# A change to a kernel

A Trainium2 kernel in Tile. Each change is traced through the code before it is run; then its result is given, and at the end why.

## The inputs

From the reference program:

~~~python
D_MODEL = 1024
BATCH = 1
SEQ = 512
DEPTH = 2
GRID_W = 64
CTX_LEN = 256
HEAD_DIM = 64
ROPE_BASE = 10000.0
EPS = 1e-6
NEG_INF = -1e30
Q_BLOCK = 128
MLA_HEADS = 8
MLA_NOPE = 64
MLA_ROPE = 32
MLA_V = 64
MLA_Q_RANK = 256
MLA_KV_RANK = 128
MLA_IN = MLA_Q_RANK + MLA_KV_RANK + MLA_ROPE
NA_HEADS = 8
NA_KR_MAX = 8
NA_KC = 16
NA_CB = 16
NA_KB = 2 * NA_KC
SWA_HEADS = 16
SWA_KV_HEADS = 2
SWA_WINDOW = 128
SWA_BLOCK = 128
D_FF = (-(-8 * D_MODEL // 3) + 255) // 256 * 256
EVEN_IN = MLA_IN + 3 * NA_HEADS * HEAD_DIM
EVEN_OUT = MLA_HEADS * MLA_V + NA_HEADS * HEAD_DIM
ODD_IN = (SWA_HEADS + 2 * SWA_KV_HEADS) * HEAD_DIM
ODD_OUT = SWA_HEADS * HEAD_DIM
N_EVEN = (DEPTH + 1) // 2
N_ODD = DEPTH // 2
kernel_name = 'hybrid_mla_natten_swa_dit'
_drawn_inputs = setup_inputs
def setup_inputs(seed: int = 0) -> dict:
    key = jax.random.key(seed)
    ks = jax.random.split(key, 20)
    nrm = jax.random.normal
    f32 = jnp.float32
    return {
        'x': nrm(ks[0], (BATCH, SEQ, D_MODEL), f32),
        'c': nrm(ks[1], (BATCH, D_MODEL), f32),
        'ctx': nrm(ks[2], (BATCH, CTX_LEN, D_MODEL), f32),
        'c_ctx': nrm(ks[3], (D_MODEL,), f32),
        'mod_w': nrm(ks[4], (DEPTH, D_MODEL, 6 * D_MODEL), f32) * (0.5 * D_MODEL ** -0.5),
        'mod_b': nrm(ks[5], (DEPTH, 6 * D_MODEL), f32) * 0.02,
        'even_w_in': nrm(ks[6], (N_EVEN, D_MODEL, EVEN_IN), f32) * D_MODEL ** -0.5,
        'mla_q_norm': 1.0 + 0.02 * nrm(ks[7], (N_EVEN, MLA_Q_RANK), f32),
        'mla_kv_norm': 1.0 + 0.02 * nrm(ks[8], (N_EVEN, MLA_KV_RANK), f32),
        'mla_w_q_up': nrm(ks[9], (N_EVEN, MLA_Q_RANK, MLA_HEADS * (MLA_NOPE + MLA_ROPE)), f32) * MLA_Q_RANK ** -0.5,
        'mla_w_uk': nrm(ks[10], (N_EVEN, MLA_HEADS, MLA_KV_RANK, MLA_NOPE), f32) * MLA_NOPE ** -0.5,
        'mla_w_uv': nrm(ks[11], (N_EVEN, MLA_HEADS, MLA_KV_RANK, MLA_V), f32) * MLA_KV_RANK ** -0.5,
        'na_rel_bias': 0.2 * nrm(ks[12], (N_EVEN, NA_HEADS, 2 * NA_KR_MAX - 1, 2 * NA_KC - 1), f32),
        'even_w_out': nrm(ks[13], (N_EVEN, EVEN_OUT, D_MODEL), f32) * EVEN_OUT ** -0.5,
        'odd_w_in': nrm(ks[14], (N_ODD, D_MODEL, ODD_IN), f32) * D_MODEL ** -0.5,
        'swa_sinks': nrm(ks[15], (N_ODD, SWA_HEADS), f32),
        'odd_w_out': nrm(ks[16], (N_ODD, ODD_OUT, D_MODEL), f32) * ODD_OUT ** -0.5,
        'ffn_w_gate_up': nrm(ks[17], (DEPTH, D_MODEL, 2 * D_FF), f32) * D_MODEL ** -0.5,
        'ffn_w_down': nrm(ks[18], (DEPTH, D_FF, D_MODEL), f32) * D_FF ** -0.5,
        'final_norm': 1.0 + 0.02 * nrm(ks[19], (D_MODEL,), f32),
    }
def setup_inputs(seed=0):
    import zlib
    import numpy as np
    out = dict(_drawn_inputs(seed))
    spreads = {}
    factors = {'mla_q_norm': 8.0,
     'mla_kv_norm': 8.0,
     'na_rel_bias': 8.0,
     'swa_sinks': 28.791,
     'final_norm': 8.108}
    for name, (base, spread) in spreads.items():
        noise = np.random.default_rng([zlib.crc32(name.encode()), seed]).standard_normal(out[name].shape)
        drawn = base * np.exp(spread * noise) if base else spread * noise
        out[name] = jnp.asarray(drawn.astype(out[name].dtype))
    for name, factor in factors.items():
        out[name] = (out[name] * factor).astype(out[name].dtype)
    return out
~~~

## The kernel

This version passes the check below. Parts that the changes do not touch are left out, as marked.

~~~python
from collections import deque
from contextlib import ExitStack, contextmanager
import numpy as np
import concourse.bass as bass
from concourse import mybir
from concourse._compat import with_exitstack
F32 = mybir.dt.float32
F32R = mybir.dt.float32r
AF = mybir.ActivationFunctionType
ALU = mybir.AluOpType
P = 128
D = 1024
KT = D // P
NL = 512
NX = 256
NT = NL + NX
GW = 64
NBLK = 4
EPS = 1e-6
BIG = -1e30
NFF = 22
DIRECT = (2, 3)
FIRST_STEPS = (5, 10), (6, 12)
CHUNKS = ((0, 4), (4, 4), (8, 4), (12, 4), (16, 4), (20, 2)), ((0, 3), (3, 3), (6, 4), (10, 4), (14, 4), (18, 4))
MLA_SCALE = 96.0 ** -0.5
LOWEST = -3.0e38
LATS = slice(0, NL)
CTXS = slice(NL, NT)
HT = NT // 2
TOK1, TOK2 = slice(0, HT), slice(HT, NT)
BUFS = dict(b=24, part=4, st=12, wr=3, wh=3, wl=3, p=8, ph=4, pl=4, sm=10, nb=2)
SIZES = dict(b=3072, st=3072, p=3072, nb=3072, wr=4096, wh=4096, wl=4096, ph=2048, pl=2048, sm=96)
PBUFS = dict(s=3, t=2, o=1, d=2)
LAG = 1
EV = "dr"
QF = 0
LQ, EACH = 50, 0
NR = "nb"
PE_MODS = ((0, 1), (0, 0), (0, 4), (0, 5))
# ... lines 40 to 48 stand in the diff
RK, RQ, RL, SQ = (2, 0), (0, 0), (0, 0), 1
PT = (("p", "p", "p", "wr"), ("p", "p", "p", "wr"), ("p",))
COPY = ("vva", "vvva", "vva")
L3 = 50
SCHED = dict(schedule_with_timeline_sim=True)
TURN = ("ttd", "ttd", "td")
LOWER = 150
LOE = {(0, 2, 0): None, (0, 2, 1): None, (0, 5, 0): None, (0, 5, 1): 1, (1, 2, 0): None, (1, 2, 1): None, (1, 5, 0): None, (1, 5, 1): None}
# ... lines 57 to 63 stand in the diff
HB = 8
NEAR = (((0, 0, 256), (256, NL, NX)), ((256, 128, 192), (448, 64, 64), (0, NL, NX)),
        ((256, 256, 192), (448, 192, 64), (0, NL, NX)), ((0, 256, 512),))
NEAR_TILES = ((0, 1, 4, 5), (4, 5, 1, 6), (4, 5, 2, 7), (2, 3, 4, 5))
def pieces(c):
    cut = [(slice(max(c.start, x.start), min(c.stop, x.stop)), v) for v, x in enumerate((LATS, CTXS))]
    return [(x, v) for x, v in cut if x.start < x.stop]
def span(n):
    return max(0, n - 1), min(NBLK, n + 2)
@with_exitstack
def hybrid_kernel(ctx: ExitStack, tc, I, out):
    nc = tc.nc
    sb = ctx.enter_context(tc.tile_pool(name="sb"))
    ps = ctx.enter_context(tc.tile_pool(name="ps", bufs=1, space=bass.MemoryType.PSUM))
    dr = ctx.enter_context(tc.tile_pool(name="dr", bufs=1, space=bass.MemoryType.DRAM))
    count = [0]
    def T(tag, shape, dt=F32):
        count[0] += 1
        if tag not in SIZES:
            return sb.tile(shape, dt, tag=tag, name=f"{tag}_{count[0]}", bufs=BUFS.get(tag, 1))
        n = int(np.prod(shape[1:]))
        t = sb.tile([P, SIZES[tag] // (2 if dt == mybir.dt.bfloat16 else 4)], dt, tag=tag, name=f"{tag}_{count[0]}",
                    bufs=BUFS[tag])[: shape[0], :n]
        if len(shape) == 3:
            t = t.rearrange("p (a b) -> p a b", a=shape[1])
        return t
    def B(dt=F32, tag="b"):
        return T(tag, [P, NT], dt)
    def PS(tag):
        count[0] += 1
        return ps.tile([P, 512], F32, tag=tag, name=f"ps{tag}_{count[0]}", bufs=PBUFS[tag])
    ring = [0]
    def PG():
        ring[0] += 1
        return PS("stsdtsd"[ring[0] % 7])
    V, S, G, PE = nc.vector, nc.scalar, nc.gpsimd, nc.tensor
    def dma(o, i, eng=None):
        return (eng or nc.sync).dma_start(f(o), f(i))
    def f(ap):
        return ap.bitcast(F32) if ap.dtype == F32R else ap
    silu, marks = [], {}
    def behind(ins, *before):
        for x in before:
            tc.add_manual_dep(ins.ins, x.ins.name, mybir.DependencyInfo(mybir.DependencyClass.NoSync,
                              mybir.DependencyReason.DATA), reason="products in one run")
        return ins
    def in_turn(*ins):
        for a, b in zip(ins, ins[1:]):
            behind(b, a)
    def const(name, shape, dt=F32, eng=None):
        t = T(name if dt is F32 else "nb", shape, F32)
        dma(t, I[name], eng)
        if dt is F32:
            return t
        r = T(name + "_r", shape, dt)
        marks["cast"] = behind(S.copy(r, t), *silu)
        return r
    cond_col, pick = T("cond_col", [P, KT, 32]), T("pick", [P, 2])
    dma(cond_col, I["cond_col"])
    cond = T("cond", [P, 2, D])
    X = [B() for _ in range(KT)]
    for k in range(KT):
        load = dma(X[k][:, LATS], I["xc"][k, :, LATS], (nc.sync, S)[k % 2])
    silu.append(behind(S.activation(cond_col, cond_col, AF.Silu), load))
    ident_r = const("ident", [P, P], F32R, G)
    ident_cast = marks["cast"]
    dma(pick, I["pick"], G)
    modb = const("modb", [P, 96], eng=G)
    def load_cond(v, load, use):
        behind(dma(cond[:, v, :], I["cond"][v].partition_broadcast(P)), load)
        behind(S.activation(cond[:, v, :], cond[:, v, :], AF.Silu), use)
    ident = f(ident_r)
    eps = T("eps", [P, 1])
    V.memset(eps, EPS)
    ones = T("ones", [P, P])
    V.memset(ones, 1.0)
    zeros = T("zeros", [P, 1])
# ... lines 141 to 154 stand in the diff
                        w = two[:, k // 2 - 2] if k > 3 else T("nb", [P, 512])
                    else:
                        w = T("st", [P, 512]) if comp == 1 else T(("ph", "pl")[k // 2 % 2], [P, 512])
# ... lines 158 to 164 stand in the diff
            for v in range(2):
                r = MOD[l, comp, v][:, 2 * c : 2 * c + 2]
                at = l * 48 + comp * 8 + 2 * c
                V.scalar_tensor_tensor(r, d[:, :4].rearrange("p (m x) -> p m x", x=2)[:, :, v], one,
                                       modb[:, at : at + 2], op0=ALU.add, op1=ALU.add)
                for m in range(2):
                    MOD[l, comp, v, 2 * c + m] = r[:, m : m + 1]
            yield
    def mod_tile(l, comp, m, vecs):
        at, ts, one = l * 48 + comp * 8 + m, {}, float(comp in (1, 4))
        if late:
            w = late[0]()
            G.dma_start(w, I["mod_w"][at])
            for v in vecs:
                if (l, comp, v) not in MOD:
                    MOD[l, comp, v] = T(f"mod{l}{comp}{v}", [P, 8])
                    first[l, comp, v] = m
                V.tensor_tensor_reduce(out=T("p", [P, D], mybir.dt.bfloat16), in0=w, in1=cond[:, v, :], op0=ALU.mult, op1=ALU.add,
                                       scale=1.0, scalar=0.0, accum_out=MOD[l, comp, v][:, m : m + 1])
                if m == KT - 1:
                    a = first.get((l, comp, v), 0)
                    t = MOD[l, comp, v][:, a:]
                    V.scalar_tensor_tensor(t, t, one, modb[:, at + a - m : at + 1], op0=ALU.add, op1=ALU.add)
                    for k in range(a, KT):
                        MOD[l, comp, v, k] = MOD[l, comp, v][:, k : k + 1]
            yield
            return
        for v in vecs:
            if m == 0:
                MOD[l, comp, v] = T(f"mod{l}{comp}{v}", [P, 8])
            ts[v] = MOD[l, comp, v][:, m : m + 1]
            first[l, comp, v] = m + 1
        if dense[0]:
            rs, ws = [], []
            for i in range(2):
                w, c = T(("ph", "pl")[i], [P, 512]), slice(512 * i, 512 * i + 512)
                dma(w, I["mod_w"][at, :, c])
                if 0 in vecs:
                    junk = T("p", [P, 512], mybir.dt.bfloat16)
                    behind(V.tensor_tensor_reduce(out=junk, in0=w, in1=cond[:, 0, c], op0=ALU.mult, op1=ALU.add, scale=1.0,
                                                  scalar=ts[0] if i else 0.0, accum_out=ts[0]), *started)
                ws.append(w)
            if 0 in vecs:
                V.scalar_tensor_tensor(ts[0], ts[0], one, modb[:, at : at + 1], op0=ALU.add, op1=ALU.add)
                MOD[l, comp, 0, m] = ts[0]
                yield
            if 1 in vecs:
                tile[0] += 1
                by_dve = TURN1[tile[0] % len(TURN1)] if tile[0] < MANY else 0
                for i, w in enumerate(ws):
                    c = slice(512 * i, 512 * i + 512)
                    if by_dve:
                        V.tensor_tensor_reduce(out=T("p", [P, 512], mybir.dt.bfloat16), in0=w, in1=cond[:, 1, c], op0=ALU.mult,
                                               op1=ALU.add, scale=1.0, scalar=ts[1] if i else 0.0, accum_out=ts[1])
                        continue
                    rs.append(T("part", [P, 1]))
                    G.tensor_tensor(w, w, cond[:, 1, c], op=ALU.mult)
                    S.activation(w, w, AF.Identity, accum_out=rs[i])
                if rs:
                    V.tensor_tensor(ts[1], rs[0], rs[1], op=ALU.add)
                V.scalar_tensor_tensor(ts[1], ts[1], one, modb[:, at : at + 1], op0=ALU.add, op1=ALU.add)
                MOD[l, comp, 1, m] = ts[1]
                yield
            return
        w = T("wr", [P, D])
        dma(w, I["mod_w"][at])
        for v, t in ts.items():
            junk = T("pl", [P, D], mybir.dt.bfloat16)
            V.tensor_tensor_reduce(out=junk, in0=w, in1=cond[:, v, :], op0=ALU.mult, op1=ALU.add, scale=1.0, scalar=0.0,
                                   accum_out=t)
            V.scalar_tensor_tensor(t, t, one, modb[:, at : at + 1], op0=ALU.add, op1=ALU.add)
            MOD[l, comp, v, m] = t
            yield
    def component(l, comp):
        if (l, comp) in PE_MODS:
            yield from mods_pe(l, comp, PG if dense[0] else PQ)
            return
# ... lines 242 to 248 stand in the diff
        for comp in (2, 4, 3, 5):
            for m in range(KT):
                yield from mod_tile(1, comp, m, (0,))
    mods = all_mods()
    def bg(n=1):
        for _ in range(n):
            next(mods, None)
    def mod(*which):
        while which not in MOD:
            bg()
        return MOD[which]
    def load_w(src, kt, m, eng=None, tag=None, after=()):
        r = T("wr", [P, kt * m])
        dma(r, src)
        h, lo = (B(F32R, tag)[:, : kt * m] if tag else T(x, [P, kt * m], F32R) for x in ("wh", "wl"))
        behind(S.copy(h, r), *after[:1])
        behind((G if eng else V).tensor_tensor(lo, r, f(h), op=ALU.subtract), *after[1:])
        return tuple(x.rearrange("p (k m) -> p k m", k=kt) for x in (h, lo))
    def mm3(outs, w, mov, first=True, last=True):
        wh, wl = w
        n = len(mov)
        begin = None
        for o, c in outs:
            for k, (mh, ml) in enumerate(mov):
                ins = PE.matmul(o, wh[:, k], mh[:, c], start=first and k == 0, stop=False)
                begin = begin or ins
                PE.matmul(o, wh[:, k], ml[:, c], start=False, stop=False)
                PE.matmul(o, wl[:, k], mh[:, c], start=False, stop=last and k == n - 1)
        return begin
    def banks(cols, get, rows=P):
        return [(get()[:rows, : c.stop - c.start], c) for c in cols]
    def PQ():
        return PS("d")
    outs = [0, None]
    def PO():
        if PBUFS["o"] > 1:
            return PS("o")[:, :NX]
        outs[0] += 1
        return outs[1][:, HALVES[outs[0] % 2]]
    def split(src, eng=None, dst=None):
        p, n = src.shape
        h, lo = dst or (B(F32R), B(F32R))
        marks["cast"] = S.copy(h[:p, :n], src)
        marks["split"] = (eng or V).tensor_tensor(lo[:p, :n], src, f(h[:p, :n]), op=ALU.subtract)
        return h, lo
    def spread(o, col):
        return PE.transpose(o, col, ident)
    def square_sum(acc, src, c, tag="p", eng=None):
        n = c.stop - c.start
        t = B(tag=tag)
        marks["square"] = S.activation(t[:, :n], src[:, c], AF.Square)
        if acc is None:
            return t
        marks["add"] = (eng or V).tensor_tensor(acc[:, :n], acc[:, :n], t[:, :n], op=ALU.add)
        return acc
    def rstd(acc, nfeat, c, r, get=PQ, tag="p"):
        n, accs = c.stop - c.start, [x for x in acc if x is not None] if type(acc) is list else [acc]
        m, d = n // P, get()
        col = T("sm", [P, 6, 2]).rearrange("p a b -> p (a b)")[:, :m]
        for j, a in enumerate(accs):
            for i in range(m):
                x = PE.matmul(d[:, i : i + 1], a[:, i * P : (i + 1) * P], ones[:, :1], start=i + j == 0,
                              stop=j == len(accs) - 1, skip_group_check=True)
                marks["sum"] = behind(x, *([marks["sum"]] if i + j else []))
        marks["root"] = S.activation(col, d[:, :m], AF.Sqrt, bias=eps, scale=1.0 / nfeat)
        marks["diag"] = V.reciprocal(col, col)
        for i in range(0, n, 512):
            w = min(512, n - i)
            d = get() if r is not None else PS("o")
            for j in range(0, w, P):
                at = (i + j) // P
                marks["spread"] = spread(d[:, j : j + P], col[:, at : at + 1].to_broadcast([P, P]))
            if r is None:
                return d
            S.copy(r[:, c.start + i : c.start + i + w], d[:, :w])
    class Columns:
        def __init__(self, bank, start):
            self.bank, self.start = bank, start
        def __getitem__(self, at):
            return self.bank[:, at[1].start - self.start : at[1].stop - self.start]
    def rms(srcs, c, r, get=PQ, tag="p"):
# ... lines 330 to 332 left out
        rstd(acc, P * len(srcs), c, r, get, tag)
    def modulate(dst, src, k, r, l, comp, v, c, eng=None, after=()):
# ... lines 335 to 340 left out
    class Norm:
        def __init__(self, src, use, eng=None, order=range(KT), two=None):
            self.src, self.use, self.eng, self.acc, self.order, self.two, self.marks = src, use, eng, None, order, two, {}
        def add(self, k, c):
            if c is self.two:
                self.acc = self.acc if k else [None] * 4
                i = (k > 3) + (k > 5) + (k > 6)
                self.acc[i] = square_sum(self.acc[i], self.src[k], c, eng=(G, V)[min(i, 1)])
# ... lines 349 to 358 left out
    def modulated(src, l, comp, eng=None, two=None):
# ... lines 360 to 365 left out
    def rope(dst, src, tabs, swap, scale=1.0, tag="b", eng=None):
# ... lines 367 to 370 left out
        eng = eng or G
# ... lines 372 to 374 left out
    def finish_pair(po, dn, nq):
        rc = T("sm", [P, 6, 2])
        V.reciprocal(rc[:, :nq], dn[:, :nq])
        for q0, n in ((0, 4), (4, 2))[: 1 if nq == 4 else 2]:
            c, d, wide = slice(q0 * P, (q0 + n) * P), PS("t"), T("pl", [P, 512])
            S.copy(wide[:, : n * P].rearrange("p (q s x) -> p q s x", s=2, x=64),
                   rc[:, q0 : q0 + n].unsqueeze(3).to_broadcast([P, n, 2, 64]))
            for i in range(n):
                spread(d[:, i * P : (i + 1) * P], wide[:, i * P : (i + 1) * P])
# ... lines 384 to 400 left out
    def units_of(lanes):
        size = lambda unit: sum(len(qs) for _, _, qs in unit)
        full, rest = [[] for _ in lanes], []
        for i, (_, blocks, qs) in enumerate(lanes):
# ... lines 405 to 413 left out
            elif rest and size(rest[-1] + cur) <= 4:
# ... lines 415 to 450 left out
    def latent_lane(h, qs, blocks):
        sc = PS("s")
        for i, n in enumerate(qs):
            h.scores(sc[:, i * NX : (i + 1) * NX], n, CTXS)
        for i, n in enumerate(qs):
# ... lines 456 to 461 left out
            take(p, slice(w, w + NX), sc[:, i * NX : (i + 1) * NX], zeros.to_broadcast([P, NX]), h.start, h.mx(n))
            take(p, slice(0, w), s, h.bias(n), h.mx(n), h.mx(n))
            exps(p, slice(0, w + NX), h.mx(n), h.dn(n))
# ... lines 465 to 479 left out
    def context_lane(h, qs, blocks):
        sc, p = PS("s"), B(tag="p")
        for i, n in enumerate(qs):
            c = slice(i * NX, (i + 1) * NX)
            h.scores(sc[:, c], n, CTXS)
            take(p, c, sc[:, c], zeros.to_broadcast([P, NX]), -LOWEST, h.mx(n))
            exps(p, c, h.mx(n), h.dn(n))
            for j in range(2):
                blocks[n, 4 + j] = p[:, i * NX + j * P : i * NX + (j + 1) * P]
        yield True
    def job(lanes, use, then=None):
        all_blocks = [{} for _ in lanes]
        for (h, qs), blocks in zip(lanes, all_blocks):
            yield from (context_lane if qs[0] > 3 else latent_lane if h.reach else near_lane)(h, qs, blocks)
        yield False
        o = PO()
        yield from weighted(o, [(h.v, blocks, qs) for (h, qs), blocks in zip(lanes, all_blocks)])
        use(o)
        if then:
            beside(then)
    def pair_jobs(hs, po, ctx_q, then):
        for qs in (((4, 5),) if ctx_q else ()) + ((0, 1), (2, 3)):
            c = slice(qs[0] * P, qs[0] * P + NX)
# ... lines 503 to 527 left out
        while side_work and (gen is None or gen in side_work):
            step()
    rate, len_jobs = [(0, 0)], [1]
    def attend(jobs, lag=LAG):
        todo = deque()
        outs[1] = PS("o") if PBUFS["o"] == 1 else None
        for j in jobs:
# ... lines 535 to 540 left out
            for x in pattern:
# ... lines 542 to 544 left out
                elif x == "f":
                    front = front and next(j)
                elif back:
# ... lines 548 to 561 left out
    def put_q(ts, scale, hi=None, lo=None, after=()):
        def use(src, c):
            for side, t in enumerate(ts):
                r, x = slice(64 * side, 64 * side + 64), slice(64 - 64 * side, 128 - 64 * side)
                if scale is None:
                    behind((hi or S.copy)(t[r, c], src[r]), *after)
                    (lo or G).tensor_tensor(t[x, c], src[r], f(t[r, c]), op=ALU.subtract)
# ... lines 569 to 601 left out
    def project(src, use, cols=(LATS, CTXS), m=P, every=2, eng=None, w=None, get=PQ):
        w = w or load_w(src, KT, m, eng)
        for c in cols:
            o, _ = banks([c], get, m)[0]
# ... lines 606 to 612 left out
    def keys_of(v, side, mixed=None):
        def get(kt):
            t, i = (v, kt) if kt < 6 else (mixed, kt - 6)
            return t[:, i * P + 64 * side : i * P + 64 * side + 64]
        return get
# ... lines 618 to 643 left out
    def chunk(comp, c):
        o, ins = PM(), []
        for k in range(KT):
            if k % 2 == 0:
                w = T("st", [P, 512]) if comp == 1 else T(("ph", "pl")[k // 2 % 2], [P, 512])
                fetch(w, I["mod_wp"][PE_MODS.index((0, comp)), c, k // 2])
            g = slice(32 * (k % 4), 32 * (k % 4) + 32)
            ins.append(PE.matmul(o[g, :NX], cond_col[:, k], w[:, NX * (k % 2) : NX * (k % 2) + NX], start=k < 4, stop=k > 3))
        run(ins[0], ins[-1])
        return o
    def chunk_put(comp, c, o):
        t, d = T("p", [P, NX]), PM()
        marks["sums"] = S.copy(t, o[:, :NX])
# ... lines 657 to 665 left out
    def load_start(k):
        w = T("wr", [P, 512])
        load = fetch(w, I["w_start"][k])
        if k < 6:
            t = T(("wh", "wl")[k % 2], [P, 1024], F32R)
# ... lines 671 to 688 left out
    for comp in (0, 1):
# ... lines 690 to 705 left out
    for c in range(4):
# ... lines 707 to 732 left out
        if c == 1:
            for k in range(KT):
                fetch(X[k][:, CTXS], I["xc"][k, :, CTXS])
# ... lines 736 to 753 left out
    def beside(gen):
        side_work.append(gen)
        return gen
    def nb_tiles(h):
        ts = [T("nb", [P, NT]) for i in range(2)]
        for i in range(2):
            dma(ts[i], I["nb"][h, i])
# ... lines 761 to 769 left out
    def gain(tiles, g0, col):
        for c in (LATS, CTXS):
            d, n = PQ(), c.stop - c.start
# ... lines 773 to 778 left out
    def gained(groups):
        d, m = PQ(), NT // P
        n = m * len(groups)
        col = T("sm", [P, 6, 2]).rearrange("p a b -> p (a b)")[:, :n]
        for i, (tiles, _) in enumerate(groups):
            acc = None
            for t in tiles:
                s = B()
                if SQ:
                    G.tensor_tensor(s, t, t, op=ALU.mult)
# ... lines 789 to 795 left out
        for i, (tiles, _) in enumerate(groups):
# ... lines 797 to 800 left out
        for i, (tiles, g0) in enumerate(groups):
# ... lines 802 to 804 left out
    rope0 = T("rope0", [P, 2, NL])
    behind(dma(rope0, I["rope0"]), marks["start"])
# ... lines 807 to 809 left out
    def projections():
        for p in range(2):
            yield from project(I["w_in0"][p], put_q(sets[p][0], 0.125), get=PG)
            yield from project(I["w_in0"][p + 4], put_k(sets[p][1], KC[0]), get=PG)
        for x in AFTER:
            if x in "012":
                lat_raw[int(x)] = B()
                yield from project(I["w_in0"][8 + int(x)], put(lat_raw[int(x)]), get=PG)
            elif x == "k":
                kr.append(B())
                yield from project(I["w_kr"], put_rope(kr[0], rope0, SWAP8, 32, tag="p"), m=32, get=PG)
            else:
                raws.append(B(tag="p"))
                i = int(x) - 5
                yield from project(I["w_in0"][(2, 6, 3, 7)[i]], put(raws[i], scale=(0.125, 1.0)[i % 2]), get=PG)
    def split_pair(p):
        tag = ("b", "st")[p - 2]
        q, k = raws[2 * p - 4 : 2 * p - 2]
        how = S.copy, G.tensor_copy, V.tensor_copy
        sets.append((new_q(tag), new_k(tag)))
        put_q(sets[p][0], None, how[RQ[p - 2]], (G, V)[RL[p - 2]])(q, slice(0, NT))
        yield
        put_k(sets[p][1], KC[1], how[RK[p - 2]])(k, slice(0, NT))
        yield
# ... lines 834 to 838 left out
    def up(w, mov, use):
        for c in (LATS, CTXS):
            o = banks([c], PQ)
            mm3(o, w, mov)
            use(*o[0])
            yield
    VM, KR, QR, KA, QA, ready = [], [], [], [], ([], []), []
    kn, qn, wu = [], [], {}
    ROPE, NOPE, USED = (slice(64, 96), slice(32, 64)), (slice(0, 64), slice(64, 128)), (slice(0, 96), slice(0, 128))
    def latent_norms():
        groups = [(lat_raw[2:], 2), (lat_raw[:2], 0)]
        yield from gained(groups)
        wu["ckv"], wu["cq"] = groups
    def mla_prepare():
        wu["kv"] = load_w(I["w_ukv"], 2, 512, G)
        w = load_w(I["w_qr"], 2, 256, G)
        wu["qn"] = load_w(I["w_qn"], 2, 512, G)
        KR.extend(split(kr[0][:32, :NT], V))
        yield
        yield from pair_ups(0)
        for i in range(2):
            t = B()
            yield from up(cut(w, i * P, P), wu["cq"], put_rope(t, rope0, SWAP8, scale=MLA_SCALE, eng=V if "r" in EV and i == 0 else None))
            QR.append(split(t, V))
            if i == 0:
                ready.append(latent_operands(0))
    def pair_ups(p):
        kn.append(B())
        qn.append(B())
        wk = wu["kv"]
        yield from up(cut((wk[0][:, 0:1], wk[1][:, 0:1]), p * P, P), wu["ckv"], put(kn[p]))
        yield from up(cut(wu["qn"], p * P, P), wu["cq"], put(qn[p], scale=MLA_SCALE))
        if p % 2 == VP:
            yield from values(p - VP)
    def values(p):
        VM.extend(B() for _ in range(2))
        wk = wu["kv"]
        for t in range(0, 6, 2):
            o = PQ()
            for i in range(2):
                tok = slice((t + i) * P, (t + i + 1) * P)
                three(o[:, i * NX : (i + 1) * NX], [x[:, tok] for x in wu["ckv"][0]],
                      [x[:, 1, p * P : p * P + NX] for x in wk], True, True)
            for j in range(2):
                copy(VM[p + j][:, t * P : (t + 2) * P].rearrange("p (t c) -> p t c", c=P),
                     o.rearrange("p (t j c) -> p t j c", t=2, j=2)[:, :, j])
            yield
    def latent_operands(h):
        p, s = divmod(h, 2)
        r, u = NOPE[s], USED[s]
        rr = slice(32 * (h % 4), 32 * (h % 4) + 32)
        if p < 2:
            if p == 0:
                KA.append([T("st", [P, NT], F32R) for _ in range(2)])
            QA[s].append([T("st", [P, NT], F32R) for _ in range(2)])
            for t in [*(KA[s] if p == 0 else ()), *QA[s][p]] if s else ():
                (V if "z" in EV else G).memset(f(t[:32]), 0.0)
            if p == 0:
                for i in range(2):
                    V.tensor_copy(KA[s][i][ROPE[s]], KR[i][:32])
        (ka, kc), (qa, qb) = KA[s], QA[s][p % 2]
        for x, (hi, lo) in ((kn[p], (ka, kc)), (qn[p], (qa, qb))):
            S.copy(hi[r], x[r])
            (V if "l" in EV and p < 1 else G).tensor_tensor(lo[r], x[r], f(hi[r]), op=ALU.subtract)
        for t, x in zip((qa, qb), QR[h // 4]):
            if "d" in EV:
                dma(t[ROPE[s]], x[rr])
            else:
                G.dma_start(t[ROPE[s]], x[rr])
        def scores(o, q, keys):
            q = slice(q * P, (q + 1) * P)
            PE.matmul(o, qa[u, q], ka[u, keys], start=True, stop=False)
            PE.matmul(o, qb[u, q], ka[u, keys], start=False, stop=False)
            PE.matmul(o, qa[u, q], kc[u, keys], start=False, stop=True)
        return scores
    VX = []
    def mix():
        t = B()
        for i in range(2):
            VX.append(t[:, 2 * P * i : 2 * P * i + 2 * P])
# ... lines 919 to 930 stand in the diff
            po = B()
            sums, mins = T("sm", [P, 6, 2]), T("sm", [P, 6, 2])
            hs = []
            for s in range(2):
                t1, ks = sets[p]
                hs.append(Head(s, stacked_scores(t1[s], ks[s]), keys_of(VN[p], s, VX[p]), None, nb_tiles(2 * p + s), -LOWEST, sums, mins))
            yield from pair_jobs(hs, po, True, finish(po, sums, 6))
            while len(sets) < min(p + 2, 4):
                step()
            ON.append(po)
    i = 0
    for _ in projections():
        i += 1
        bg(int(i * DBG) - int(i * DBG - DBG))
    dense[0] = False
    attend(na_jobs())
    drain()
    def in_rows(src, dst=None):
        h, lo = dst or (B(F32R), B(F32R))
        half_blocks = lambda x: x[:, LATS].rearrange("p (n r c) -> p r n c", n=GW // HB, c=HB)
        rows = lambda x: x[:, LATS].rearrange("p (r n c) -> p r n c", n=GW // HB, c=HB)
        S.copy(rows(h), half_blocks(src))
        S.copy(h[:, CTXS], src[:, CTXS])
        V.tensor_tensor(rows(lo), half_blocks(src), rows(f(h)), op=ALU.subtract)
        V.tensor_tensor(lo[:, CTXS], src[:, CTXS], f(h[:, CTXS]), op=ALU.subtract)
        return h, lo
    OM, O = [], []
    def mla_jobs():
        phase[0], lower[0] = 1, LOWER
        rate[0] = STEPS[1], BG[0][4]
        ready.append(latent_operands(1))
        for h in range(8):
            p, s = divmod(h, 2)
            if s == 0:
                g = beside(pair_ups(p + 1)) if p < 3 else None
                po = B()
                sums, mins = T("sm", [P, 6, 2]), T("sm", [P, 6, 2])
            yield from head_jobs(Head(s, ready[h], keys_of(VM[p], s), lambda n: (0, 4), lambda n: zeros.to_broadcast([P, NL]),
                                      -LOWEST, sums, mins), po, finish(po, sums, 6) if s else None)
            if s == 0 and g:
                drain(g)
            if h < 6:
                ready.append(latent_operands(h + 2))
            if h == 6:
                O.extend(in_rows(o) for o in ON)
            if s == 1:
                OM.append(po)
    attend(mla_jobs())
    drain()
    dense[0] = True
    late.append(lambda: T("rope0", [P, D]))
    H = []
    for k in range(KT):
        t = B()
        dma(t, I["xn"][k])
        H.append(t)
    O += [in_rows(o, (B(F32R, "st"), B(F32R, "st"))) for o in OM]
    def add_residual(m, o, l, comp, v, c, dst=None, base=None):
        base = base or H[m]
        if c is TOK2:
            for x, v in pieces(c):
                ins = add_residual(m, o[:, x.start - HT : x.stop - HT], l, comp, v, x, dst, base)
            return ins
        g = mod(l, comp, v, m)
        return V.scalar_tensor_tensor((dst or base)[:, c], o, g, base[:, c], op0=ALU.mult, op1=ALU.add)
    def fetched(m, c, tag="p"):
        t = B(tag=tag)
        G.dma_start(t[:, c], home[m][:, c])
        return t
    ahead, soon = {}, []
    def kept_w(src, m):
        if 2 < m < 6:
            soon.append(load_w(I["w_in1"][(8, 9, 0)[m - 3]], KT, P))
        return ahead[m]
    def keep_groups(k0, kc):
        n = NT // (kc * P)
        for a in range(0, KT, n):
            z = min(a + n, KT)
            r, t = T("wr", [P, n * kc * P]), [T("nb", [P, NT], F32R) if a == 0 else B(F32R, "st") for _ in range(2)]
            c = slice(0, (z - a) * kc * P)
            dma(r[:, c].rearrange("p (m c) -> p m c", m=z - a),
                I["w_dn"][0, a:z, :, k0 * P : (k0 + kc) * P].rearrange("m p c -> p m c"))
# ... lines 1013 to 1015 left out
    def output(src, mov, l, comp, streams, norm, units, dst=None, keep=False, base=None, wait=0):
        rest, kept, done = iter(()), [], []
        for i, (c, v) in enumerate(streams):
# ... lines 1019 to 1022 left out
            for m in range(KT):
# ... lines 1024 to 1028 left out
                if i and norm.two:
                    behind(ins, *(own[x] for x in {2: ("sum",), 4: ("spread",)}.get(m, ())))
                    before = before + [own["diag"]] if m == 2 else before
                done.append(behind(add_residual(m, o[0][0], l, comp, v, c, dst and dst[m], base and base(m, c)), *before))
                if c is TOK1:
                    G.dma_start(home[m], H[m])
# ... lines 1035 to 1049 left out
    def combined(src, l, comp, c1, c2):
# ... lines 1051 to 1054 left out
        def unit(tag):
            if not room.get(tag):
# ... lines 1057 to 1059 left out
        def modulated_to(t, src, k, r, c, at, after=()):
# ... lines 1061 to 1110 left out
        return Norm(src, use, G if l else None, (0, 4, 1, 5, 2, 6, 3, 7)), ops, sums
    def parts(t, h, lo, after=()):
# ... lines 1113 to 1116 left out
    output(lambda m: I["w_out0"][m], O, 0, 2, ((TOK2, 0), (TOK1, 0)), norm, BG[2])
    def product(o, w, x, first=False):
        for k in range(4):
            wh, wl = (y[:, k * P : k * P + P] for y in w)
            xh, xl = x[k]
            PE.matmul(o, wh, xh, start=first and k == 0, stop=False, skip_group_check=not first)
            PE.matmul(o, wh, xl, start=False, stop=False, skip_group_check=not first)
            PE.matmul(o, wl, xh, start=False, stop=k == 3, skip_group_check=not first)
    class Pair:
        def __init__(self, l, j, ops, cs, tag, after=()):
# ... lines 1127 to 1129 left out
        def weights(self):
            h = [slice(0, 512), slice(512, 1024)]
            g, u = T("wr", [P, D]), T("wr", [P, D])
            dma(g, I["w_gu"][self.l, self.j, 0])
            dma(u, I["w_gu"][self.l, self.j, 1])
            two = lambda: (T("wh", [P, D], F32R), T("wl", [P, D], F32R))
# ... lines 1136 to 1138 left out
            s1, s2 = T("pl", [P, 512]), T("ph", [P, 512])
            behind(V.tensor_tensor(s1, u[:, h[0]], u[:, h[1]], op=ALU.add), *self.after)
            V.tensor_tensor(s2, s1, g[:, h[0]], op=ALU.subtract)
            self.s2 = parts(s2, *(x[:, h[0]] for x in w2))
# ... lines 1143 to 1147 left out
            V.tensor_tensor(s4, g[:, h[1]], s2, op=ALU.subtract)
# ... lines 1149 to 1159 left out
        def body(self):
            self.y = PG()[:, : self.w]
            product(self.z, self.s2, self.ops["T2"])
# ... lines 1163 to 1167 left out
        def tail(self):
# ... lines 1169 to 1172 left out
            for c in (self.c2, self.c1) if self.w > NX else (slice(0, 2 * self.w),):
                V.tensor_tensor(self.s[:, c], self.s[:, c], self.t[:, c], op=ALU.mult)
                parts(self.s[:, c], *(x[:, c] for x in self.dst))
    def first_pairs(l, ops, cs, tags, own):
        panels = [(j, i) for j in range(DIRECT[l]) for i in range(2)]
        tiles = [([B(F32R, tags[j]) for _ in range(2)], B(tag="p")) for j in range(DIRECT[l])]
        ws = {}
        def half(ns, second):
            for n in ns:
                if n not in ws:
                    ws[n] = load_w(I["w_gu"][l, panels[n][0], panels[n][1]], KT, P,
                                   after=(own["square"], own["add"]) if n == 2 else ())
            c, a, os = cs[second], (("11", "21"), ("12", "22"))[second], [PG()[:, : cs[0].stop] for _ in ns]
            for x, k in enumerate((0, 4, 1, 5, 2, 6, 3, 7)):
                for n, o in zip(ns, os):
                    after = when.pop(len(steps), ())
                    steps.append(behind(three(o, [y[:, k] for y in ws[n]], ops[a[k // 4]][k % 4], x == 0, x == 7)[0], *after))
# ... lines 1190 to 1208 left out
    def ffn(l, ops, sums, cs, tags, own, more, down, final):
        for ci, (k0, kc) in enumerate(CHUNKS[l]):
            hs, last = [], None
            ahead.clear()
            for j in range(k0, k0 + kc):
# ... lines 1214 to 1218 left out
                elif j >= DIRECT[l]:
# ... lines 1220 to 1229 left out
            src = lambda m: I["w_dn"][l, m, :, k0 * P : (k0 + kc) * P]
# ... lines 1231 to 1235 left out
            if ci < len(CHUNKS[l]) - 1:
                for m in range(KT):
                    down(m, lambda: ahead.get(m) or load_w(src(m), kc, P), hs)
# ... lines 1239 to 1241 left out
    norm1, A = modulated(new, 1, 0, G, LATS)
    def down0(m, w, hs):
# ... lines 1244 to 1248 left out
        G.dma_start(home[m], t)
# ... lines 1250 to 1261 left out
    dma(rope1, I["rope1"])
    mask = T("nb", [P, 384])
    dma(mask, I["swa_mask"])
# ... lines 1265 to 1268 left out
    def swa_queries(p, every=1, get=PQ):
        q, sets[p] = B(), new_q()
        yield from project(I["w_in1"][p], put_rope(q, rope1, SWAP16, scale=0.125), (LATS,), every=every, get=get)
# ... lines 1272 to 1283 left out
    for i in range(2):
        beside(project(None, kv_use[i], (CTXS,), w=kv[i], get=PG))
# ... lines 1286 to 1305 left out
    def swa_jobs():
        for p in range(8):
# ... lines 1308 to 1312 left out
            yield from pair_jobs(hs, po, False, swa_finish(p, po, sums, mins))
# ... lines 1314 to 1316 left out
    for p in range(1, 8):
        beside(swa_queries(p))
# ... lines 1319 to 1323 left out
    rate[0] = STEPS[2], 0
# ... lines 1325 to 1333 left out
    output(lambda m: I["w_out1"][m], O, 1, 2, ((HALVES[1], 0), (HALVES[0], 0)), norm, (0, 0), wait=1)
# ... lines 1335 to 1339 left out
    def final1(src, hs):
# ... lines 1341 to 1352 left out
        def factors(col):
            d = PS("o")[:, :NX]
# ... lines 1355 to 1362 left out
        def square(m, c, sq):
            t = B(tag="p")[:, :NX]
# ... lines 1365 to 1368 left out
            return [(G if m < 4 else V).tensor_tensor(sq[-1], sq[-1], t, op=ALU.add)][m < 4 :]
        for c in HALVES:
            sq, turn = [], []
            for m in range(KT):
                if c is HALVES[0]:
                    kept.append(ahead.get(m) or load_w(src(m), len(hs), P, None, "b"))
                elif m == 2:
                    last, col, ins = root(first, PQ())
                    turn.append(ins)
                elif m == 3:
                    d, last = factors(col)
                elif m > 4:
                    turn += outputs(d, HALVES[0], (2 * m - 10, 2 * m - 9), (nc.sync,))
                o = PG()[:, :NX]
# ... lines 1383 to 1393 left out
        _, col, ins = root(sq, PQ())
# ... lines 1395 to 1408 left out
def _arrange(a):
# ... lines 1410 to 1418 left out
    w = [a["mod_w"][l, :, c * D : c * D + D].reshape(4, 2, P, 4, NX).transpose(3, 0, 2, 1, 4) for l, c in PE_MODS]
    r["mod_wp"] = np.stack(w).reshape(-1, 4, 4, P, 512)
# ... lines 1421 to 1439 left out
    tiles = []
# ... lines 1441 to 1447 left out
    none = np.zeros((8, P, NX), np.float32)
    r["nb"] = np.stack([np.concatenate([tiles[a], none, tiles[b]], axis=2) for a, b in ((0, 1), (3, 2))], axis=1)
# ... lines 1450 to 1468 left out
def kernel(**inputs):
# ... lines 1470 to 1472 left out
    from concourse import mybir as _mybir
    from concourse.bass_utils import run_bass_kernel_spmd as _run
# ... lines 1475 to 1485 left out
~~~

## The check

Each version is built for the chip and then run in the instruction-level simulator with its race detector on. The run must end, and the outputs must be finite and agree with the reference within bounds. A version can fail by a data race, a semaphore race, a deadlock, NaN or inf, wrong values, a read of memory that it has not written, or a refusal by the build. The simulator fills memory that was never written with NaN and refuses most reads of bytes that still belong to an earlier tile. Tile gives a tile its slot at its first write; tiles of one tag take their slots in the order in which the code first writes them, while other ready work may be reordered; a deadlock over slots is found when the kernel is built.

## Change 1, to the kernel above

~~~diff
--- before.py
+++ after.py
@@ -40,9 +40,9 @@
 KEEP = 1
 OUTQ = 1
 E1, EF = 1, 1
-ORDER = ("2", "n3", "m", "")
+ORDER = ("2s", "n3", "m", "")
 AFTER = "012k5678"
-DBG = 0.38
+DBG = 0.335
 KC = (0, 1, 0)
 VP = 0
 TURN1, MANY = (0,), 0
@@ -57,7 +57,7 @@
 PATTERN = ("fbsfbsfbbsfs",) * 3
 BG = ((0, 0, 0, 0, 0), (2, 3), (0, 0), (0, 0))
 FIRST = 2000
-STEPS = ((2, 3, 4, 4), 5, 3)
+STEPS = ((6, 4, 4, 4), 5, 3)
 HALVES = (slice(0, 256), slice(256, 512))
 SWAP8 = [(i // 16) * 16 + (i % 16 + 8) % 16 for i in range(32)]
 SWAP16 = [(i + 16) % 32 for i in range(32)]
@@ -141,14 +141,20 @@
     G.memset(zeros, 0.0)
     MOD, picks, started = {}, [], []
     dense, tile, late, first = [True], [-9], [], {}
-    def mods_pe(l, comp, get):
+    def mods_pe(l, comp, get, wide=None):
         one = float(comp in (1, 4))
         for v in range(2):
             MOD[l, comp, v] = T(f"mod{l}{comp}{v}", [P, 8])
         for c in range(4):
             o = get()
             for k in range(KT):
-                if k % 2 == 0:
+                if k % 4 == 0 and wide:
+                    ws = T(wide[k // 4], [P, 1024])
+                    for i in range(2):
+                        G.dma_start(ws[:, 512 * i : 512 * i + 512], I["mod_wp"][PE_MODS.index((l, comp)), c, k // 2 + i])
+                if wide:
+                    w = ws[:, 512 * (k // 2 % 2) : 512 * (k // 2 % 2) + 512]
+                elif k % 2 == 0:
                     if comp == 5:
                         if k == 4:
                             two = T("rope0", [P, 2, 512])
@@ -158,7 +164,7 @@
                     (G if comp == 5 else nc.sync).dma_start(w, I["mod_wp"][PE_MODS.index((l, comp)), c, k // 2])
                 g = slice(32 * (k % 4), 32 * (k % 4) + 32)
                 PE.matmul(o[g, :NX], cond_col[:, k], w[:, NX * (k % 2) : NX * (k % 2) + NX], start=k < 4, stop=k > 3)
-            t, d = T("p", [P, NX]), get()
+            t, d = T("wr" if wide else "p", [P, NX]), get()
             S.copy(t, o[:, :NX])
             for m in range(2):
                 behind(PE.matmul(d[:, 2 * m : 2 * m + 2], t[:, m * P : (m + 1) * P], pick, start=True, stop=True), *picks)
@@ -242,7 +248,7 @@
         for m in range(KT):
             yield from mod_tile(l, comp, m, (0, 1))
     def all_mods():
-        for comp in (2, 4, 3, 5):
+        for comp in (2, 3, 5):
             yield from component(0, comp)
         for comp in (1, 0):
             yield from component(1, comp)
@@ -919,12 +925,14 @@
             v = VN[len(VX) - 1]
             for r, c in ((slice(0, 64), slice(2 * P, 4 * P)), (slice(64, 128), slice(0, 2 * P))):
                 G.tensor_copy(VX[-1][r], v[r, c])
+    def scales():
+        yield from mods_pe(0, 4, PQ, ("wh", "wl"))
     def na_jobs():
         for p in range(4):
             if p == 3:
                 lower[0] = L3
             for x in ORDER[p]:
-                beside(split_pair(int(x)) if x in "23" else {"n": latent_norms, "m": mla_prepare}[x]())
+                beside(split_pair(int(x)) if x in "23" else {"n": latent_norms, "m": mla_prepare, "s": scales}[x]())
             rate[0] = STEPS[0][p], BG[0][p]
             if p % 2 == 0:
                 mix()
~~~

### Trace

1. The diff in its order.
   - `ORDER[0]` goes from "2" to "2s": one more side generator is queued at p == 0.
   - `DBG` goes from 0.38 to 0.335: fewer `bg` steps in the projection loop.
   - `STEPS[0]` goes from (2, 3, 4, 4) to (6, 4, 4, 4): the value stored in `rate[0]` for pairs 0 and 1.
   - `mods_pe` gains `wide`. Weights then come in two [P, 1024] tiles of the named tags by `G.dma_start`, and `w` is half of `ws`.
   - `t` takes tag "wr" in place of "p" when `wide`.
   - `all_mods` drops component 4 of layer 0.
   - `scales` runs `mods_pe(0, 4, PQ, ("wh", "wl"))`, and `na_jobs` maps "s" to it.

2. `ORDER`: could "s" reach `int(x)`? The expression is `int(x) if x in "23" else {...}[x]()`. "s" is not in "23", and the dictionary now holds "s". `scales` is defined before `na_jobs` is run. Closed.

3. `DBG`: does the background generator stop at a safe place? `projections` runs 2 × 2 + 8 = 12 projects of two column groups each. The yield inside `project` is left out; `every=2` over 8 k suggests 4 per group, so 96 in all. The loop telescopes to int(96 × 0.38) = 36 before and int(96 × 0.335) = 32 after. Component (0, 2) goes through `mod_tile` in its dense branch: 8 tiles × 2 yields = 16. Component 4 gave 4, component 3 gives 16. So 36 was 16 + 4 + 16 and 32 is 16 + 16. In both versions the generator rests at the last yield of component 3, where `MOD[l, comp, 1, m] = ts[1]` has already been set and `ws` has no later reader. The drop of 4 matches the four yields taken out. If the unseen count were slightly lower, a tile of "ph" and "pl" would stay open through attention, but 24 groups of 4 fit the old constant exactly.

4. What resumes next? Component 5 of layer 0, as before. `PG if dense[0] else PQ` is evaluated when `component` reaches it, which is after the loop in both versions. `BG[0]` is all zeros, so attention adds no `bg` of its own. Nothing moves here.

5. Removed component 4: can `mod(0, 4, v, m)` loop for ever? `while which not in MOD: bg()` never ends if the entry does not come from `mods`. Entries now come only from `scales`. It is queued by `beside` at p == 0, and `attend(na_jobs())` is followed by `drain()`, whose printed loop runs `while side_work and (gen is None or gen in side_work): step()`. With no argument it empties the list. Layer 0's scale of component 4 belongs to the feed-forward norm, built for `output(lambda m: I["w_out0"][m], O, 0, 2, ...)` after `attend(mla_jobs())`. The printed attention and projections name no component 4. So all keys exist first. Closed by that `drain()`.

6. Are all columns written? `c` runs 0..3, `r = MOD[l, comp, v][:, 2 * c : 2 * c + 2]`, and each pass records `2 * c + m` for m = 0, 1: columns 0..7 for both v. `one` is 1.0 because comp 4 is in (1, 4). `at` = 0 + 32 + 2c, as before.

7. Indexing of the wide weights. At k = 0, `k % 4 == 0` and `wide[0]` = "wh"; the loop loads slabs 0 and 1 into columns 0..511 and 512..1023. k = 0, 1 give `512 * (k // 2 % 2)` = 0; k = 2, 3 give 512. At k = 4 the tag is "wl" with slabs 2 and 3; k = 4, 5 take 0 and k = 6, 7 take 512. In the old path slab `k // 2` served k and k + 1 with `NX * (k % 2)` inside it, and this is unchanged. `PE_MODS.index((0, 4))` = 2, in range; each slab is [P, 512] by `reshape(-1, 4, 4, P, 512)`. The last read, k = 7, is 512 + 256..1023, inside the tile.

8. Sizes and types. `SIZES["wh"]` and `SIZES["wl"]` are 4096 bytes, and 1024 fp32 values are exactly 4096. "wr" is 4096 and holds 256 fp32. The tiles are F32, filled by an F32 DMA without a cast; matmuls stay F32 by F32 with `cond_col`. A plain DMA from GpSimd is legal. The destination has 128 partitions, stepped in dim 0.

9. PSUM. `o` and `d` both come from `PQ`, tag "d", two banks. The four quadrants of `o` start with k < 4 and accumulate with k > 3. The Trainium skill's PSUM page says a first matmul clears bits per bank × quadrant, so k = 1's start leaves quadrant 0's sums alone, and k = 4..7 add to the right ones. In `d`, the two matmuls with `start=True` write disjoint columns 0..1 and 2..3 and neither accumulates later, so the second clearing loses nothing. `S.copy` reads all 128 partitions of `o` after all four quadrants are written. Tile orders each of these accesses by its tracked dependence.

10. Can "d" run out? Other printed users during this phase are `gained` and the `up` calls of the side generators. `finish_pair` takes "t", scores take "s", `job` takes "o". One chunk's `o` and `d` are both allocated and consumed between two yields; `o` frees at the copy and `d` at the two `scalar_tensor_tensor` reads. No bank stays open across a yield. Closed.

11. Slots of "wh" and "wl", three each. Who holds them at p == 0? The projections' weights, whose matmuls precede `attend`, so they release without needing `scales`. `mla_prepare` takes three long-lived pairs (`wu["kv"]`, the query-rope weights, `wu["qn"]`), which would fill both tags. Could those be first written before a chunk of `scales`? "m" is queued at p == 2, behind "2", "s", "n" and "3". The body of `step` is left out; the fact that `n` must precede `m`, with `wu["ckv"]` read there, shows list order is relied on. So the four chunks' tiles come first and free after four matmuls each. Chunk 3's "wh" needs chunk 0's matmuls, which need only their DMA, `o` and `cond_col`. No cycle.

12. Slots of "wr", three. `PT` puts one of every four probability tiles in "wr", so attention tiles live there too. With `LAG` = 1 two jobs overlap. `near_lane`'s allocation is left out, but four tiles for a job would be one "wr" each, two live at most, leaving one for `t`. `t` is written by `S.copy` and freed by two matmuls in the same step, with no attention result among its inputs. Then `mla_prepare`'s "wr" loads coexist with the same tiles already, so `t` adds a shorter holder. Moving `t` off "p" spares the eight "p" slots that the four `raws` occupy.

13. Does the longer side list delay a needed set? After pair p the loop `while len(sets) < min(p + 2, 4): step()` forces progress. Before pair 1's jobs, sets holds at least 2; `split_pair(2)` is first in the list and appends at its start. For pair 3, steps pass through `scales` and `latent_norms` until `split_pair(3)` appends. `raws[2:4]` stay in "p" a little longer in code order, through `scales`, which takes no "p". Bounded, and no new "p" writer is ahead of their release.

14. `STEPS`: a larger number in `rate[0]`. The rest of `attend` is left out, but the old tuple already used 4 and the value steers only how side work is spread. No data depends on it.

15. Added instructions among neighbours. Eight GpSimd DMAs per pair of chunks' tiles, sixteen in all, have no earlier readers other than the slot's previous user, and Tile tracks them. `cond_col`, `pick` and `modb` have their own tags and are still held, since component 5 reads them later too.

16. Weighing: every index, size and key closes. The riskiest new access is the "wh"/"wl" tiles beside weights that `mla_prepare` holds, closed by `ORDER` putting "s" at p == 0 and "m" at p == 2. What remains is a slot cycle in "wr" through unseen lines of `near_lane`, or a `bg` count off by one; neither is shown. The forecast is a pass.

Verdict before the run: it passes the check (chance of passing: 85 in 100).

### Result

The version passed the check. It also gave the right result on a Trainium2 chip.

## Why change 1 passed

A near version deadlocked:

~~~text
DeadlockException: Deadlock detected!
Tile rope0_344_1663 (needed by I-1664, InstDMACopy from kernel.py::164) is waiting for a slot of tag 'rope0' of pool 'sb' (bufs=1); all of that tag's slots are held by rope0_173_688.
Tile st_474_2211 (needed by I-2217, InstTensorCopy from kernel.py::573) is waiting for a slot of tag 'st' of pool 'sb' (bufs=12); all of that tag's slots are held by st_161_652, st_162_653, st_163_654, st_164_655, st_165_656, st_166_657, st_167_658, st_168_659, st_169_660, st_170_661, st_171_662, st_172_663.
[cut]
~~~

From that version to this one:

~~~diff
--- before.py
+++ after.py
@@ -41,7 +41,7 @@
 OUTQ = 1
 E1, EF = 1, 1
-ORDER = ("s2", "n3", "m", "")
+ORDER = ("2s", "n3", "m", "")
 AFTER = "012k5678"
-DBG = 0.38
+DBG = 0.335
 KC = (0, 1, 0)
 VP = 0
@@ -165,5 +165,5 @@
                 g = slice(32 * (k % 4), 32 * (k % 4) + 32)
                 PE.matmul(o[g, :NX], cond_col[:, k], w[:, NX * (k % 2) : NX * (k % 2) + NX], start=k < 4, stop=k > 3)
-            t, d = T("p", [P, NX]), get()
+            t, d = T("wr" if wide else "p", [P, NX]), get()
             S.copy(t, o[:, :NX])
             for m in range(2):
~~~

The place most likely to break is how far the `mods` generator runs during the projections. Removing component 4 takes four yields out of `all_mods`. With `DBG = 0.38` about 36 steps are taken, assuming 96 projection yields; components 2 and 3 give 16 + 16 = 32, so the other four run component 5's four chunks during the projections.

Component 5 is in `PE_MODS`, and its `two = T("rope0", [P, 2, 512])` shares the single slot of tag `rope0` with the rope table, which `mla_prepare` still reads through `put_rope(t, rope0, ...)` during attention. `DBG = 0.335` gives int(32.16) = 32, so the generator stops at the end of component 3. Component 5 then takes the slot once the table is dead.

The near version kept `DBG = 0.38`. Its message names this wait: `rope0_344_1663`, needed by I-1664, an `InstDMACopy`, held by `rope0_173_688`. The second wait, `st_474_2211`, is likely a consequence: attention cannot advance to release the twelve `st` tiles. The cut message does not show the whole cycle, nor whether `ORDER` or the tag of `t` mattered. The slot rule comes from the code (`bufs` default 1) and the message.

The trace in hindsight. The forecast was right. Step 3 decided it: the 32 steps, 16 + 16, recount correctly, though the 96 yields rest on left-out lines of `project`. It weighed only too few steps; the danger was too many, with component 5 asking for `rope0`. Step 4 noted component 5 next without looking at that slot.

Step 12 is false in "the eight "p" slots that the four `raws` occupy": four `raws` occupy four of eight slots. Step 10 is false in "Other printed users during this phase are `gained` and the `up` calls": `values` also calls `PQ`, through `pair_ups(0)`. Step 16 calls "wh"/"wl" the riskiest; the message names `rope0`.

Steps 11 to 14 lean on left-out lines; the pass settles the "wr" and `bg` doubts.

To carry over. When work is removed from a background generator that is stepped a fixed number of times, recount where it now stops, and check whether the next stage asks for a single-slot tag whose current tile is still to be read.
